# A change to a kernel

A Trainium2 kernel in Tile. Each change is traced through the code before it is run; then its result is given, and at the end why.

## The inputs

From the reference program:

~~~python
D_MODEL = 1024
BATCH = 1
SEQ = 256
DEPTH = 1
ATT_HEADS = 8
ATT_HEAD_DIM = 128
ATT_WIDTH = ATT_HEADS * ATT_HEAD_DIM
MOBA_BLOCK = 256
MOBA_TOPK = 3
Q_CHUNK = 128
ROPE_THETA = 500000.0
ROPE_DIM = ATT_HEAD_DIM // 4
GDN_HEADS = 8
GDN_KDIM = 128
GDN_VDIM = 128
GDN_KWIDTH = GDN_HEADS * GDN_KDIM
GDN_VWIDTH = GDN_HEADS * GDN_VDIM
CONV_WIDTH = 4
GDN_CHUNK = 64
EPS = 1e-6
NEG = -1e30
IN_SPLITS = [ATT_WIDTH, ATT_WIDTH, ATT_WIDTH, ATT_WIDTH,
             GDN_KWIDTH, GDN_KWIDTH, GDN_VWIDTH, GDN_VWIDTH,
             GDN_HEADS, GDN_HEADS,
             D_MODEL, D_MODEL]
IN_COLS = int(sum(IN_SPLITS))
IN_OFFSETS = [int(o) for o in np.cumsum(IN_SPLITS)[:-1]]
PLE_DIM = 256
MLA_HEADS = 8
MLA_NOPE_DIM = 64
MLA_ROPE_DIM = 32
MLA_V_DIM = 64
Q_LORA_RANK = 384
KV_LORA_RANK = 256
SB_HEADS = 8
SB_HEAD_DIM = 64
MLA_WIDTH = MLA_HEADS * MLA_V_DIM
SB_WIDTH = SB_HEADS * SB_HEAD_DIM
MIX_WIDTH = MLA_WIDTH + SB_WIDTH
ROPE_THETA_2 = 10000.0
Q_BLOCK = 128
def setup_inputs(seed=0):
    out = dict(first_inputs(seed))
    for name, value in second_inputs(seed + 1).items():
        if name != "x":
            out[name + "_2"] = value
    return out
def setup_inputs(seed=0):
    import zlib
    import numpy as np
    out = dict(_drawn_inputs(seed))
    spreads = {}
    factors = {'b_router_2': 2.797, 'b_gu_2': 8.0, 'b_dn_2': 8.0, 'g_ple_2': 22.497}
    for name, (base, spread) in spreads.items():
        noise = np.random.default_rng([zlib.crc32(name.encode()), seed]).standard_normal(out[name].shape)
        drawn = base * np.exp(spread * noise) if base else spread * noise
        out[name] = __import__('jax').numpy.asarray(drawn.astype(out[name].dtype))
    for name, factor in factors.items():
        out[name] = (out[name] * factor).astype(out[name].dtype)
    return out
~~~

## The kernel

This version passes the check below. Parts that the changes do not touch are left out, as marked.

~~~python
from contextlib import ExitStack
import concourse.bass as bass
import concourse.tile as tile
from concourse import mybir
from concourse._compat import with_exitstack
F32 = mybir.dt.float32
F32R = mybir.dt.float32r
I32 = mybir.dt.int32
U32 = mybir.dt.uint32
AF = mybir.ActivationFunctionType
ALU = mybir.AluOpType
AX = mybir.AxisListType
P = 128
S = 256
D = 1024
# ... lines 16 to 46 left out
    off, at = {}, 0
# ... lines 48 to 54 left out
def tile_net(ctx: ExitStack, tc: tile.TileContext, a: dict, dbg=None):
    nc = tc.nc
    V, A, G, T, SY = nc.vector, nc.scalar, nc.gpsimd, nc.tensor, nc.sync
    dbg = dbg or {}
    cst = ctx.enter_context(tc.tile_pool(name="cst", bufs=1))
    st = ctx.enter_context(tc.tile_pool(name="st", bufs=1))
    sm = ctx.enter_context(tc.tile_pool(name="sm", bufs=4))
    hres = cst.tile([P, 2, D], F32, name="hres")
    xsrc = a["x"][0].rearrange("(t p) d -> p t d", p=P)
    SY.dma_start(hres[:, 0], xsrc[:, 0])
    cuts = [0, _COFF["iota"][0], _COFF["ones"][0], _CARR.shape[1]]
    ctab = [cst.tile([P, cuts[i + 1] - cuts[i]], F32, name=f"C{i}") for i in range(2)]
    SY.dma_start(ctab[0], a["const"][:, :cuts[1]])
    def cc(k):
        o, n = _COFF[k]
        i = max(i for i in range(3) if cuts[i] <= o)
        return ctab[i][:, o - cuts[i]:o - cuts[i] + n]
    ident = cc("ident")
    RAW, HL = 3, 2
    raws = [(st, "raw", RAW)]
    parts = [(st, HL)]
# ... lines 76 to 82 stand in the diff
            for pool, name, nb in raws:
                if i < nb:
                    break
                i -= nb
# ... lines 87 to 93 stand in the diff
            raw = load(src, kc, n)
        i = count[1] % sum(n_ for _, n_ in parts)
        count[1] += 1
        pool, nb = parts[0] if i < parts[0][1] else parts[1]
        hi = pool.tile([P, 2048], F32R, name="whi", bufs=nb)
        lo = pool.tile([P, 2048], F32R, name="wlo", bufs=nb)
        m = kc * n
        split(hi[:, :m], lo[:, :m], raw[:, :m], by)
        v = lambda t: t[:, :m].rearrange("p (k n) -> p k n", k=kc)
        return v(hi), v(lo)
    def rows_piece(W, i, pool=None):
        nh, k0 = i // 2, (i % 2) * 4
        return load(W[k0 * P:(k0 + 4) * P, nh * 512:(nh + 1) * 512], 4, 512, pool)
    def proj_rows(pp, w, W, xh, xl, evac, raw=(), wide=2, name="pm"):
        pcs = []
        for i in range(4):
            r_ = raw[i] if i < len(raw) else rows_piece(W, i)
# ... lines 111 to 116 left out
                    h_ = w.tile([P, 2, 512], F32R, name="w4")
                    l_ = w.tile([P, 2, 512], F32R, name="w4")
# ... lines 119 to 130 left out
    def proj_tok_g(pp, w, xh, xl, nk, n, evac, raw=None):
        ps = [pp.tile([P, 512], F32, name="pm") for _ in range(2)]
        step = min(nk, 2048 // n)
        for k0 in range(0, nk, step):
            kc = min(step, nk - k0)
# ... lines 136 to 147 left out
    def proj_tok_first(pp, w, xh, xl, n, evac, between, raw=(None, None)):
# ... lines 149 to 152 left out
            ps = pp.tile([P, 512], F32, name="pm")
# ... lines 154 to 161 left out
    def proj_T_g(pp, w, xh, xl, nk, evac, raw=None):
        ps = [pp.tile([P, 512], F32, name="pm") for _ in range(2)]
        for k0 in range(0, nk, 4):
            hi, lo = piece(w[k0 * P:(k0 + 4) * P], 4, 512, raw and raw[k0 // 4])
            for b in range(2):
                for j in range(2):
                    ns = slice((2 * b + j) * P, (2 * b + j + 1) * P)
# ... lines 169 to 180 left out
        for _ in g:
# ... lines 182 to 186 left out
    def together(fill, gens, per=2.5):
        gens = list(gens)
        while True:
# ... lines 190 to 196 left out
            while fill is not None and (t < per or not gens):
# ... lines 198 to 202 left out
                else:
                    gens.append(r)
            if fill is None and not gens:
                return
    class Pool:
        def __init__(self, pool, **bufs):
            self.pool, self.bufs = pool, bufs
        def tile(self, shape, dt, name):
            return self.pool.tile(shape, dt, name=name, bufs=self.bufs[name])
    class Pair:
        def __init__(self, w):
            self.t = [w.tile([P, 4, S], F32R, name="w4") for _ in range(2)]
        def __getitem__(self, key):
            _, c, sl = key if len(key) == 3 else (*key, slice(None))
            return self.t[c // 4][:, c % 4, sl]
# ... lines 218 to 223 stand in the diff
        def __getitem__(self, key):
            return self.p[(key[0], key[1] + self.c0) + tuple(key[2:])]
    def rsqrt(ss, n, scale, eps, name):
        t = sm.tile([P, 16], F32, name="rs_t")
        r = sm.tile([P, 16], F32, name=name)
        V.tensor_scalar(t[:, :n], ss, scale, eps, ALU.mult, ALU.add)
        G.tensor_tensor(r[:, :n], t[:, :n], cc("nhalf")[:, :n], ALU.pow)
        return r
    def transpose(out, in_):
        k = in_.shape[0]
        T.transpose(out, in_, ident[:k, :k])
# ... lines 235 to 238 left out
    def split(hi, lo, src, by=None):
        A.copy(hi, src)
        (by or V).tensor_tensor(lo, src, hi.bitcast(F32), ALU.subtract)
# ... lines 242 to 250 left out
    def norm_T(wk, pm, x, gname, xh, xl, tiles=(0, 1)):
# ... lines 252 to 254 left out
            u = us[t] = wk.tile([P, D], F32, name="w4")
# ... lines 256 to 260 left out
                ps = pm.tile([P, 4, P], F32, name="pm")
# ... lines 262 to 267 left out
    def softmax_T(wk, pm, heads, qT, kT, scale, normalise, res):
        rsum = sm.tile([P, 2, 4], F32, name="sf_r")
        p1 = wk.tile([P, 4, 256], F32, name="w4")
        p0 = wk.tile([P, 4, 256], F32, name="w4")
# ... lines 272 to 278 left out
                ps = pm.tile([P, per, kn], F32, name="pm")
# ... lines 280 to 293 left out
        PT = []
        dst = [wk.tile([P, 4, P], F32, name="w2") for _ in range(3)]
        for i, (pr, k0) in enumerate(((p0, 0), (p1, 0), (p1, P))):
            ps = pm.tile([P, 4, P], F32, name="pm")
# ... lines 298 to 310 left out
    keep = Pool(ctx.enter_context(tc.tile_pool(name="keep", bufs=1)), w4=4)
    ORDER = "01kstvo"
    cp = ctx.enter_context(ExitStack())
    pp = cp.enter_context(tc.tile_pool(name="pp", bufs=4, space=bass.MemoryType.PSUM))
    with ExitStack() as c1:
        wk = c1.enter_context(tc.tile_pool(name="wk", bufs=1))
        pm = c1.enter_context(tc.tile_pool(name="ps", bufs=4, space=bass.MemoryType.PSUM))
# ... lines 318 to 321 left out
        ps = pm.tile([P, P], F32, name="pm")
        transpose(ps[:, :8], v0)
        V.tensor_copy(vT[:, :8], ps[:, :8])
        xh = Pair(w)
        xl = Pair(w)
        norm_T(w, pm, x, "pre_norm_w", xh, xl)
        ctab.append(wk.tile([P, cuts[3] - cuts[2]], F32, name="C2"))
# ... lines 329 to 332 left out
        rows = [("conv_w", 96), ("gdn_norm_w", 1), ("g_cq_2", 3), ("g_ckv_2", 2),
                ("g_out_mla_2", 4), ("g_out_sb_2", 4), ("g_attn_2", 8), ("g_ple_2", 8)]
        vr = wk.tile([P, P], F32, name="vrow1")
        at = 0
        for n, k in rows:
            voff[n] = 8 + at
            src = a[n]
            src = src.rearrange("o t (c p) -> (o t c) p", p=P) if n == "conv_w" else src.rearrange("o (c p) -> (o c) p", p=P)
            SY.dma_start(vr[at:at + k], src)
            at += k
        ps = pm.tile([P, P], F32, name="pm")
# ... lines 344 to 390 left out
            ps = pp.tile([16, 256], F32, name="pm")
# ... lines 392 to 399 left out
            ps = pm.tile([P, 2, 16], F32, name="pm")
# ... lines 401 to 415 left out
            ps = pm.tile([P, 4, 8], F32, name="pm")
# ... lines 417 to 426 left out
        def conv_half(hh, res):
            for i in range(3):
                cv = w.tile([P, 4, S], F32, name="w4")
                def ev(b, ps, i=i, cv=cv):
# ... lines 431 to 452 left out
            ps = pm.tile([P, 4, P], F32, name="pm")
# ... lines 454 to 458 left out
        def gdn_half(hh, cq, ck, cv):
            hs = slice(hh * 4, hh * 4 + 4)
            KQ = [w.tile([P, 4, 2, P], F32, name="w4") for _ in range(2)]
            KT = w.tile([P, 4, S], F32, name="w4")
            vb = w.tile([P, 2, 4, P], F32, name="w4")
            kdec = w.tile([P, 4, P], F32, name="w2")
            MT, QK, TT, Ts = [], [], [], []
            for t in range(2):
                ts = slice(t * P, (t + 1) * P)
                dm = w.tile([P, 4, P], F32, name="w2")
                gl = w.tile([P, 4, P], F32, name="w2")
# ... lines 470 to 499 left out
                mq = w.tile([P, 4, 2, P], F32, name="w4")
                for b in range(2):
                    ps = pm.tile([P, 2, 2, P], F32, name="pm")
# ... lines 503 to 518 left out
            for li, s in enumerate(LEVELS):
                ev = [Ts[t].rearrange("p h (b o s) -> p h b o s", o=2, s=s)[:, :, :, 0] for t in range(2)]
                ys, pss = [], []
                for t in range(2):
                    ps = pm.tile([P, 4, 64], F32, name="pm")
# ... lines 524 to 531 left out
                        ps = pm.tile([P, 4, 64], F32, name="pm")
# ... lines 533 to 537 left out
                    ps = pm.tile([P, 4, 64], F32, name="pm")
# ... lines 539 to 556 left out
            o = w.tile([P, 2, 4, P], F32, name="w4")
# ... lines 558 to 573 left out
            oT = w.tile([P, 4, S], F32, name="w4")
# ... lines 575 to 587 left out
        def attn_proj(hh, tok):
            for i, nm in enumerate("qkv"):
                z = w.tile([P, 2, 4, P], F32, name="w4")
                def ev(t, ps, z=z, nm=nm):
# ... lines 592 to 599 left out
        def attn_half(hh, tok):
            qk = {}
            for nm in "qk":
                d = w.tile([P, 4, S], F32, name="w4")
# ... lines 604 to 610 left out
            PT, _ = res[0]
            oT = w.tile([P, 4, S], F32, name="w4")
# ... lines 613 to 617 left out
            ps = pm.tile([P, 4, P], F32, name="pm")
# ... lines 619 to 623 left out
        def z_half(base, hh, res):
            sz = w.tile([P, 4, S], F32, name="w4")
            def ev(b, ps):
# ... lines 627 to 631 left out
        def gate_half(br, hh, res):
            gt = w.tile([P, 4, S], F32, name="w4")
            def ev(b, ps):
# ... lines 635 to 639 left out
        def fill():
            c0, c1_, t0, t1 = [], [], {}, {}
# ... lines 642 to 661 left out
        mg = [w.tile([P, 4, S], F32, name="w4") for _ in range(2)]
        for br, (sz, wn) in enumerate(((sza, "w_branch_a"), (szb, "w_branch_b"))):
            oh = Pair(w)
# ... lines 665 to 667 left out
            for hh in range(2):
                def ev(b, ps, br=br, hh=hh):
# ... lines 670 to 683 left out
        pnw = w.tile([P, D], F32, name="w4")
        SY.dma_start(pnw, a["post_norm_w"].broadcast_to([P, D]))
        oo = [w.tile([P, D], F32, name="w4") for _ in range(2)]
        ssq = sm.tile([P, 2, 2], F32, name="po_ss")
        def ev(t, nh, ps):
# ... lines 689 to 701 left out
        xh = Pair(keep)
        xl = Pair(keep)
# ... lines 704 to 708 left out
        cq = w.tile([P, 2, 384], F32, name="w4")
        ckv = w.tile([P, 2, 288], F32, name="w4")
# ... lines 711 to 713 left out
        qtok = [w.tile([P, 8, 96], F32, name="w4") for _ in range(2)]
        ktok = [w.tile([P, 8, 96], F32, name="w4") for _ in range(2)]
        vm = w.tile([P, 2, 8, 64], F32, name="w4")
        om = w.tile([P, 2, 8, 64], F32, name="w4")
        osb = w.tile([P, 2, 8, 64], F32, name="w4")
# ... lines 719 to 731 left out
                ps = pm.tile([P, 4, P], F32, name="pm")
# ... lines 733 to 738 left out
        def lora(g):
            def ev(t, ps):
# ... lines 741 to 751 left out
            qT = w.tile([P, 4, S], F32, name="w4")
            kT = w.tile([P, 4, S], F32, name="w4")
            for src, dst in ((qtok, qT), (ktok, kT)):
                for t in range(2):
                    ps = pm.tile([P, 4, P], F32, name="pm")
# ... lines 757 to 764 left out
                ps = pm.tile([P, 4, 64], F32, name="pm")
# ... lines 766 to 773 left out
        def stick(g, qsT, ksT):
            sp0 = w.tile([P, 4, S], F32, name="w4")
            sp1 = w.tile([P, 4, P], F32, name="w2")
            ls0 = w.tile([P, 4, S], F32, name="w4")
            ls1 = w.tile([P, 4, P], F32, name="w2")
            zs = []
            for par in range(2):
                rs = slice(64 * par, 64 * par + 64)
                hs = slice(2 * par, 2 * par + 2)
                z0 = pm.tile([P, 2, S], F32, name="pm")
                z1 = pm.tile([P, 2, P], F32, name="pm")
# ... lines 785 to 805 left out
                ps = pm.tile([P, 2, S], F32, name="pm")
# ... lines 807 to 811 left out
            ps = pm.tile([P, 4, P], F32, name="pm")
# ... lines 813 to 819 left out
            for t in range(2):
                ps = pm.tile([P, 4, 64], F32, name="pm")
                for j in range(4):
                    hs = slice((4 * g + j) * 64, (4 * g + j) * 64 + 64)
# ... lines 824 to 829 left out
        wo, pcs, acc, turned, ready, vs = [], [], [], [], [], []
# ... lines 831 to 838 left out
            ps = pm.tile([P, 4, P], F32, name="pm")
# ... lines 840 to 853 left out
        def out_first():
# ... lines 855 to 861 left out
            acc.extend(pp.tile([P, 512], F32, name="pm") for _ in range(4))
# ... lines 863 to 872 left out
            qsT = w.tile([P, 4, S], F32, name="w4")
            ksT = w.tile([P, 4, S], F32, name="w4")
# ... lines 875 to 885 left out
                    v_ = w.tile([P, 2, 512], F32, name="w4")
# ... lines 887 to 905 left out
    raws += [(raw2, "raw", RAW2), (raw2, "whi", 2), (raw2, "wlo", 2), (st, "whi", HL), (st, "wlo", HL)]
    parts.append((raw2, 2))
    NE = 32
    NJ = 15
    wgu = a["w_gu_2"].rearrange("o e d f -> (o e d) f")
    wdn = a["w_dn_2"].rearrange("o e d f -> (o e d) f")
    def pieces(units):
        for i in range(len(units) + 1):
            if i < len(units):
# ... lines 915 to 931 stand in the diff
            if not r:
                r.append(nc.values_load(ap, engines=[mybir.EngineType.SP], min_val=0, max_val=NE - 1) * D)
            return r[0]
        return row
    with ExitStack() as c3:
        kp = c3.enter_context(tc.tile_pool(name="kp", bufs=1))
        vm_ = kp.tile([P, 2, NE], F32, name="vm_")
        gate = kp.tile([P, 2, NE], F32, name="gate")
        sel = kp.tile([P, 2, NE], F32, name="sel")
        selp = kp.tile([P, 2, NE], F32, name="selp")
        ov = kp.tile([P, NE], F32, name="ov")
        st0 = kp.tile([P, NE], F32, name="st0")
        ce = kp.tile([P, NE], F32, name="ce")
        cnt = kp.tile([P, NE], F32, name="cnt")
        vo = kp.tile([P, 2], F32, name="vo")
        eidi = kp.tile([P, NE], I32, name="eidi")
        vp = kp.tile([P, 2, NE], F32, name="vp")
        gp = kp.tile([P, 2, NE], F32, name="gp")
        o0 = kp.tile([P, NE], F32, name="o0")
        novi = kp.tile([P, 1], I32, name="novi")
        bguT = kp.tile([P, NE, 16], F32, name="bguT")
# ... lines 953 to 958 left out
        def place(i):
            col = lambda x, y: lambda t: (x if i < NS else y)[:, t, i:i + 1]
            bias = lambda: bguT[:, i]
            v = [col(vm_, vp)] + [lambda t: vo[:, t:t + 1]] * (i == DBL)
            return dict(v=v, g=col(gate, gp), bias=lambda: bguT[:, i],
                        row=(lambda: i * D) if i < NS else in_register(eidi[0:1, i:i + 1]))
        def unit(ps_, i):
            return dict(places=ps_, at=i)
        def kind(b):
            return "pair" if len(b["places"]) == 2 else "double" if len(b["places"][0]["v"]) == 2 else "single"
        def rows_of(b):
            return [(v, p["g"]) for p in b["places"] for v in p["v"]]
        with ExitStack() as c4:
            wk = c4.enter_context(tc.tile_pool(name="wk3", bufs=1))
            pm = c4.enter_context(tc.tile_pool(name="pm3", bufs=4, space=bass.MemoryType.PSUM))
            gmo = wk.tile([P, D], F32, name="gmo")
            SY.dma_start(gmo, a["g_moe_2"].broadcast_to([P, D]))
            brt = wk.tile([P, NE], F32, name="brt")
            SY.dma_start(brt, a["b_router_2"].broadcast_to([P, NE]))
            wr = wk.tile([P, 8, NE], F32, name="wr")
            SY.dma_start(wr, a["w_router_2"][0].rearrange("(k p) e -> p k e", p=P))
# ... lines 980 to 988 stand in the diff
                if len(units[-1]["places"]) == 1 and len(units) > 1 and DBL not in (i, i - 1):
                    units[-1]["places"].append(places[i])
                else:
                    units.append(unit([places[i]], i))
            order = pieces(units)
            ready = ahead(order, RAW + RAW2 + 4)
            rr, ut = [], []
            us = [wk.tile([P, D], F32, name="u", bufs=2) for _ in range(2)]
            uTs = [wk.tile([P, 8, P], F32, name="uT", bufs=2) for _ in range(2)]
            ssq = sm.tile([P, 2, 2], F32, name="po_ss")
            def turn(t, b):
                hs = slice(b * 512, b * 512 + 512)
                V.tensor_tensor(us[t][:, hs], hres[:, t, hs], gmo[:, hs], ALU.mult)
                ps = pm.tile([P, 4, P], F32, name="pm")
                for j in range(4):
                    transpose(ps[:, j], us[t][:, (4 * b + j) * P:(4 * b + j + 1) * P])
                A.copy(uTs[t][:, 4 * b:4 * b + 4], ps)
                sq = wk.tile([P, 512], F32, name="sq")
                A.activation(sq, hres[:, t, hs], AF.Square, accum_out=ssq[:, t, b:b + 1])
                if b:
                    s1 = sm.tile([P, 1], F32, name="po_s1")
                    V.tensor_tensor(s1, ssq[:, t, 0:1], ssq[:, t, 1:2], ALU.add)
                    rr.append(rsqrt(s1, 1, 1.0 / D, EPS, "n_r"))
            def choose(t):
                lg = lgs[t]
                ps = pm.tile([P, NE], F32, name="pm")
                for k in range(8):
                    T.matmul(ps, uTs[t][:, k], wr[:, k], start=k == 0, stop=k == 7)
                V.scalar_tensor_tensor(lg, ps, rr[t][:, :1], brt, ALU.mult, ALU.add)
                i8 = wk.tile([P, 8], U32, name="i8", bufs=2)
                f8 = wk.tile([P, 8], F32, name="f8", bufs=2)
                V.max(m8[t], lg)
                V.max_index(i8, m8[t], lg)
                V.tensor_copy(f8, i8)
# ... lines 1023 to 1032 stand in the diff
                for t in range(2):
                    out_part(t, nh, *rest[nh], 4)
                    o = hres[:, t, nh * 512:nh * 512 + 512]
                    V.tensor_tensor(o, o, acc[2 * t + nh], ALU.add)
                    late.append((t, nh))
                    if len(late) > 1:
                        turn(*late.pop(0))
            turn(*late.pop(0))
            if "h2" in dbg:
                SY.dma_start(dbg["h2"].rearrange("(t p) d -> p t d", p=P), hres)
# ... lines 1043 to 1045 left out
            ps = pm.tile([P, 3, NE], F32, name="pm")
# ... lines 1047 to 1054 left out
            for t in range(2):
                ut.append(keep.tile([P, D], F32, name="w4"))
                A.activation(ut[t], us[t], AF.Copy, scale=rr[t][:, :1])
        def gates():
            for t in range(2):
                nm = kp.tile([P, 1], F32, name="nm", bufs=2)
# ... lines 1061 to 1064 left out
                sg = kp.tile([P, 1], F32, name="sg", bufs=2)
# ... lines 1066 to 1085 left out
        def changes():
            V.tensor_scalar(n0, o0, -1.0, 1.0, ALU.mult, ALU.add)
            for src, dst, own in ((vm_, vp, vo), (gate, gp, None)):
                x2 = kp.tile([P, 2, NE], F32, name="x2")
                V.tensor_tensor(x2, src, bm(o0, 2), ALU.mult)
                e = kp.tile([P, 2], F32, name="e", bufs=2)
                V.tensor_reduce(e, x2, AX.X, ALU.add)
                V.tensor_tensor(dst, src, bm(n0, 2), ALU.mult)
                for t in range(2):
                    V.scalar_tensor_tensor(dst[:, t], o0, src[:, t, DBL:DBL + 1], dst[:, t], ALU.mult, ALU.add)
                V.tensor_copy(dst[:, :, DBL], e)
# ... lines 1097 to 1103 stand in the diff
            V.tensor_tensor(x3, bc(o0, 16), bm(bguT[:, DBL], NE), ALU.mult)
            V.tensor_tensor(bguT, bguT, bc(n0, 16), ALU.mult)
            V.tensor_tensor(bguT, bguT, x3, ALU.add)
            V.tensor_copy(bguT[:, DBL], e)
            yield
        def overflow():
            V.tensor_scalar(ov, cnt, 64.0, None, ALU.is_gt)
            V.tensor_tensor(st0, ov, o0, ALU.mult)
            V.scalar_tensor_tensor(ov, cnt, 128.0, ov, ALU.is_gt, ALU.add)
            V.scalar_tensor_tensor(ov, cnt, 192.0, ov, ALU.is_gt, ALU.add)
            V.tensor_tensor(ov, ov, st0, ALU.subtract)
            cs = [ce, kp.tile([P, NE], F32, name="cs")]
            V.tensor_copy(cs[1], ov)
            for i in range(5):
# ... lines 1118 to 1120 left out
                V.tensor_tensor(d_[:, n:], s_[:, n:], s_[:, :NE - n], ALU.add)
# ... lines 1122 to 1126 left out
        wk = c3.enter_context(tc.tile_pool(name="wk4", bufs=1))
        ph = c3.enter_context(tc.tile_pool(name="ph", bufs=4, space=bass.MemoryType.PSUM))
        pm = c3.enter_context(tc.tile_pool(name="pm4", bufs=4, space=bass.MemoryType.PSUM))
        def gather(b):
            vs = [v for v, _ in rows_of(b)]
            nb = len(vs)
# ... lines 1133 to 1137 left out
            n = nb * 64
            yield
            for z in range(2):
                ps = pm.tile([P, 4, P], F32, name="pm")
                for c_ in range(4):
                    ds_ = slice((4 * z + c_) * P, (4 * z + c_ + 1) * P)
                    for t in range(2):
                        T.matmul(ps[:, c_, :n], ut[t][:, ds_], dd[:, t, :nb], start=t == 0, stop=t == 1)
                A.copy(b["xs"][:, 4 * z:4 * z + 4, :n], ps[:, :, :n])
                yield
        def scatter_rows(b):
            dg = wk.tile([P, 2, 2, 64], F32, name="dg", bufs=1)
            rs = rows_of(b)
            for t in range(2):
                for i, (v, g) in enumerate(rs):
                    n = 3 - len(rs)
                    V.tensor_scalar(dg[:, t, i:i + n], bm(iota, n), v(t), g(t), ALU.is_equal, ALU.mult)
            yield
# ... lines 1156 to 1164 stand in the diff
            n = 1 if kd == "single" else 2
            m = 8 // n
            for z in range(n):
                gl = []
# ... lines 1169 to 1180 stand in the diff
                        bi = bi[:, :, :, None].broadcast_to([P, m, 2, 64])
                        V.tensor_tensor(g.rearrange("p c (e s) -> p c e s", e=2), ps.rearrange("p c (e s) -> p c e s", e=2), bi, ALU.add)
                    else:
                        V.tensor_tensor(g, ps, bc(b["places"][0]["bias"]()[:, cs], 64 * n), ALU.add)
                    if i:
                        V.tensor_scalar(g, g, 7.0, -7.0, ALU.min, ALU.max)
# ... lines 1187 to 1220 stand in the diff
            def refill():
                while len(ready) < slots() - 1 - len(held):
                    r = ahead_or_none(order)
                    if r is None:
                        return
                    ready.append(r)
            def nxt():
                if not ready:
# ... lines 1229 to 1236 stand in the diff
                        continue
                    for i in range(2):
                        if kd == "pair":
                            c_, w_, zz = chunk, ws[i], z
                            first, last = c_ == 0, c_ == nchunks - 1
                        else:
                            c_ = chunk + i
                            w_, zz = (ws[i], z) if len(ws) == 2 else (ws[0], z + i)
                            first, last = c_ < 2, c_ >= nchunks - 2
                        T.matmul(o[64 * i:64 * i + 64], x(i, c_), w_[:, zz, sl], start=first, stop=last)
            chores = []
            def chore():
                while chores:
                    try:
                        next(chores[0])
                        return
                    except StopIteration:
                        chores.pop(0)
            def flush():
                while chores:
                    chore()
            def after(i):
                chores.extend(f(held) for f in more.get(i, ()))
            for _ in gather(units[0]):
                pass
            after(-1)
            if n > 1:
                chores.append(gather(units[1]))
            done = []
            for i in range(n + 1):
                if i < n:
                    b = units[i]
                    kd = kind(b)
                    xs = b["xs"]
                    x = lambda h, c_: xs[:, c_] if h is None else xs[:, c_, 64 * h:64 * h + 64] if kd == "pair" else xs[:, c_, :64]
                    hp = [ph.tile([P, 512], F32, name="ph") for _ in range(4)]
# ... lines 1273 to 1288 stand in the diff
                            chore()
                    chores.append(scatter_rows(b))
                if i:
                    b = units[i - 1]
                    kd = kind(b)
                    act = b["act"]
                    m = 8 // len(act)
                    half = lambda t_, c_: t_[:, c_ % m]
                    x = lambda h, c_: (half(act[c_ // m], c_) if h is None else
                                       half(act[c_ // m], c_)[:, 64 * h:64 * h + 64] if kd == "pair" else half(act[c_ // m], c_))
                    yp = [pm.tile([P, 512], F32, name="pm") for _ in range(2)]
                    for q in range(4):
# ... lines 1301 to 1335 stand in the diff
        def blocks(held):
            nov.append(nc.values_load(novi[0:1, 0:1], min_val=0, max_val=NJ))
            yield
        def further():
            every = raws[:]
            raws[:] = raws[:1]
            count[0] = 0
            with tc.If(nov[0] > 0):
                with tc.For_i(0, nov[0]) as jv:
                    ji = wk.tile([P, 2], I32, name="ji")
                    cur = wk.tile([P, 2, 2], F32, name="cur")
                    oh = wk.tile([P, NE], F32, name="oh")
                    x1 = wk.tile([P, NE], F32, name="x1")
                    bs = wk.tile([P, 2], F32, name="bs")
                    jf = wk.tile([P, 1], F32, name="jf")
                    V.tensor_copy(jf, iota16[:, bass.ds(jv, 1)])
                    V.tensor_scalar(x1, st0, jf, None, ALU.is_le)
                    V.scalar_tensor_tensor(oh, ce, jf, x1, ALU.is_gt, ALU.mult)
                    V.tensor_scalar(x1, st0, jf, -64.0, ALU.subtract, ALU.mult)
                    V.scalar_tensor_tensor(x1, o0, 64.0, x1, ALU.mult, ALU.add)
                    V.tensor_scalar(x1, x1, 65.0, None, ALU.add)
                    V.tensor_tensor(x1, x1, oh, ALU.mult)
                    V.tensor_reduce(bs[:, 0:1], x1, AX.X, ALU.add)
                    V.tensor_tensor(x1, oh, iota32, ALU.mult)
                    V.tensor_reduce(bs[:, 1:2], x1, AX.X, ALU.add)
                    V.tensor_copy(ji, bs)
                    for t in range(2):
                        V.tensor_tensor(x1, oh, selp[:, t], ALU.mult)
                        V.tensor_reduce(cur[:, 0, t:t + 1], x1, AX.X, ALU.add)
                        V.tensor_tensor(x1, oh, gate[:, t], ALU.mult)
                        V.tensor_reduce(cur[:, 1, t:t + 1], x1, AX.X, ALU.add)
                    V.tensor_scalar(cur[:, 0], cur[:, 0], bs[:, 0:1], None, ALU.subtract)
                    ej = nc.values_load(ji[0:1, 1:2], engines=[mybir.EngineType.SP], min_val=0, max_val=NE - 1)
# ... lines 1369 to 1375 stand in the diff
        pv = []
        def embed(held):
            held.append(1)
            w_ = load(a["w_ple_proj_2"][0], 2, D)
            pt = wk.tile([P, 2, 256], F32, name="sw", bufs=4)
            nc.gpsimd.dma_start(pt, a["p_2"][0, 0].rearrange("(t p) d -> p t d", p=P))
            ps = pm.tile([P, 2, 2, P], F32, name="pm")
            for t in range(2):
                for k in range(2):
                    transpose(ps[:, k, t], pt[:, t, k * P:(k + 1) * P])
            pT = wk.tile([P, 2, S], F32, name="sw", bufs=4)
# ... lines 1387 to 1399 stand in the diff
        last = run(units, order, ready, {-1: first, 2: [biases], 4: [blocks], len(units) - 3: [embed]})
        if "h3" in dbg:
            SY.dma_start(dbg["h3"].rearrange("(t p) d -> p t d", p=P), hres)
            return
        count[1] = 0
        gate_w = [rows_piece(a["w_ple_gate_2"][0], i, big) for i in range(4)]
        gate_w[0] = piece(None, 4, 512, gate_w[0])
        further()
# ... lines 1408 to 1415 stand in the diff
            s1 = sm.tile([P, 1], F32, name="po_s1")
            V.tensor_tensor(s1, ssq[:, t, 0:1], ssq[:, t, 1:2], ALU.add)
            return rsqrt(s1, 1, 1.0 / D, EPS, "n_r")
        for t in range(2):
            ts = slice(t * P, (t + 1) * P)
            drain(combine(last, (t,)))
            for b in range(2):
                ps = pm.tile([P, 4, P], F32, name="pm")
                for j in range(4):
                    transpose(ps[:, j], hres[:, t, (4 * b + j) * P:(4 * b + j + 1) * P])
                uT = wk.tile([P, 4, P], F32, name="sw", bufs=4)
                V.tensor_tensor(uT, ps, bc(vecs("g_ple_2", 4 * b, 4), P), ALU.mult)
                split(xh.part(4 * b, 4, ts), xl.part(4 * b, 4, ts), uT)
            for b in range(2):
                sg = wk.tile([P, 512], F32, name="sw", bufs=4)
                A.activation(sg, hres[:, t, b * 512:b * 512 + 512], AF.Square, accum_out=ssq[:, t, b:b + 1])
            rr.append(total(t))
            for i in ((1, 2), (3,))[t]:
                gate_w[i] = piece(None, 4, 512, gate_w[i])
        ssq = sm.tile([P, 2, 2], F32, name="po_ss")
        og = {}
        def ev(t, nh, ps):
            ns = slice(nh * 512, nh * 512 + 512)
# ... lines 1439 to 1445 stand in the diff
            V.tensor_tensor(og[nh], o, gf[:, ns], ALU.mult)
            if nh == 0:
                return
            r = total(t)
            for b in range(2):
                o = og[b]
                if b:
                    V.tensor_scalar(o, o, r[:, :1], None, ALU.mult)
                else:
                    A.activation(o, o, AF.Copy, scale=r[:, :1])
                SY.dma_start(a["out"][0, t * P:(t + 1) * P, b * 512:b * 512 + 512], o)
        proj_rows(ph, None, None, xh, xl, ev, gate_w, 4, "ph")
_INS = ["x", "pre_norm_w", "w_in", "conv_w", "a_log", "dt_bias", "gdn_norm_w", "w_branch_a", "w_branch_b", "w_out",
        "post_norm_w", "p_2", "positions_2", "w_in_2", "g_attn_2", "g_cq_2", "w_uq_2", "g_ckv_2", "w_ukv_2",
        "g_out_mla_2", "g_out_sb_2", "w_o_2", "g_moe_2", "w_router_2", "b_router_2", "w_gu_2", "b_gu_2", "w_dn_2",
        "b_dn_2", "g_ple_2", "w_ple_gate_2", "w_ple_proj_2", "g_final_2"]
# ... lines 1462 to 1476 left out
~~~

## The check

Each version is built for the chip and then run in the instruction-level simulator with its race detector on. The run must end, and the outputs must be finite and agree with the reference within bounds. A version can fail by a data race, a semaphore race, a deadlock, NaN or inf, wrong values, a read of memory that it has not written, or a refusal by the build. The simulator fills memory that was never written with NaN and refuses most reads of bytes that still belong to an earlier tile. Tile gives a tile its slot at its first write; tiles of one tag take their slots in the order in which the code first writes them, while other ready work may be reordered; a deadlock over slots is found when the kernel is built.

## Change 1, to the kernel above

~~~diff
--- before.py
+++ after.py
@@ -76,7 +76,7 @@
     count = [0, 0]
     def slots():
         return sum(n_ for _, _, n_ in raws)
-    def load(src, kc, n, pool=None):
+    def load(src, kc, n, pool=None, rows="(k p) n -> p k n"):
         if pool is None:
             i = count[0] % slots()
             count[0] += 1
@@ -87,7 +87,7 @@
         else:
             (pool, nb), name = pool, "raw"
         raw = pool.tile([P, 2048], F32, name=name, bufs=nb)
-        SY.dma_start(raw[:, :kc * n].rearrange("p (k n) -> p k n", k=kc), src.rearrange("(k p) n -> p k n", p=P))
+        SY.dma_start(raw[:, :kc * n].rearrange("p (k n) -> p k n", k=kc), src.rearrange(rows, p=P))
         return raw
     def piece(src, kc, n, raw=None, by=None):
         if raw is None:
@@ -218,6 +218,14 @@
         def part(self, c0, n, sl=slice(None)):
             assert c0 // 4 == (c0 + n - 1) // 4
             return self.t[c0 // 4][:, c0 % 4:c0 % 4 + n, sl]
+    class Room:
+        def __init__(self):
+            t = st.tile([P, 2048], F32R, name="raw", bufs=RAW)
+            self.t = t.rearrange("p (c s) -> p c s", c=8)
+        def __getitem__(self, key):
+            return self.t[key]
+        def part(self, c0, n, sl=slice(None)):
+            return self.t[:, c0:c0 + n, sl]
     class View:
         def __init__(self, pair, c0):
             self.p, self.c0 = pair, c0
@@ -915,17 +923,17 @@
                 rs = [p["row"]() for p in units[i]["places"]]
                 for k in range(8):
                     for r in rs:
-                        yield wgu[bass.ds(r + k * P, P)], 1, 2 * D
+                        yield wgu[bass.ds(r + k * P, P)], 1, 2 * D, "(k p) n -> p k n"
             if i:
                 rs = [p["row"]() for p in units[i - 1]["places"]]
                 for q in range(4):
                     for r in rs:
-                        yield wdn[bass.ds(r + q * 2 * P, 2 * P)], 2, D
+                        yield wdn[bass.ds(r + q * 2 * P, 2 * P)], 2, D, "(p k) n -> p k n"
     def ahead_or_none(order):
-        for src, kc, m in order:
-            return load(src, kc, m), kc, m
+        for src, kc, m, rows in order:
+            return load(src, kc, m, None, rows), kc, m
     def ahead(order, n, pool=None):
-        return [(load(src, kc, m, pool), kc, m) for src, kc, m in (next(order) for _ in range(n))]
+        return [(load(src, kc, m, pool, rows), kc, m) for src, kc, m, rows in (next(order) for _ in range(n))]
     def in_register(ap):
         r = []
         def row():
@@ -980,9 +988,9 @@
             sums = wk.tile([P, 2, P], F32, name="sums")
             SY.dma_start(sums, a["const"][:, cuts[2]:cuts[2] + 2 * P].rearrange("p (a b) -> p a b", a=2))
             ones, ustr = sums[:, 0], sums[:, 1]
-            brs = [wk.tile([P, P], F32, name="br", bufs=4) for _ in range(4)]
-            for g in range(4):
-                SY.dma_start(brs[g], a["b_gu_2"][0].rearrange("e (c p) -> (e c) p", p=P)[g * P:(g + 1) * P])
+            brs = [wk.tile([P, 2 * P], F32, name="br", bufs=2) for _ in range(2)]
+            for g in range(2):
+                SY.dma_start(brs[g], a["b_gu_2"][0].rearrange("e (q f) -> (e q) f", f=2 * P)[g * P:(g + 1) * P])
             places = [place(i) for i in range(NE)]
             units = [unit(places[:1], 0)]
             for i in range(1, NE):
@@ -1023,10 +1031,11 @@
                 V.tensor_scalar(sel[:, t], iota32, f8[:, 0:1], None, ALU.is_equal)
                 for k in range(1, 4):
                     V.scalar_tensor_tensor(sel[:, t], iota32, f8[:, k:k + 1], sel[:, t], ALU.is_equal, ALU.add)
-            for g in range(4):
-                ps = pm.tile([P, P], F32, name="pm")
-                transpose(ps, brs[g])
-                A.copy(bguT[:, g * 8:(g + 1) * 8].rearrange("p e c -> p (e c)"), ps)
+            for g in range(2):
+                ps = pm.tile([P, 2, P], F32, name="pm")
+                for k in range(2):
+                    transpose(ps[:, k], brs[g][:, k::2])
+                A.copy(bguT[:, g * 16:(g + 1) * 16].rearrange("p e (q k) -> p k (e q)", k=2), ps)
             late = []
             rest.append(piece(None, 4, 512, wo[3]))
             for nh in range(2):
@@ -1097,7 +1106,7 @@
                 if own:
                     V.tensor_scalar(own, e, -64.0, None, ALU.add)
                 yield
-            x3 = wk.tile([P, NE, 16], F32, name="y", bufs=2)
+            x3 = wk.tile([P, NE, 16], F32, name="sw", bufs=4)
             V.tensor_tensor(x3, bguT, bc(o0, 16), ALU.mult)
             e = kp.tile([P, 16], F32, name="e16")
             V.tensor_reduce(e, x3.rearrange("p e c -> p c e"), AX.X, ALU.add)
@@ -1156,9 +1165,10 @@
             ps = pm.tile([P, 2, P], F32, name="pm")
             for t in range(2):
                 transpose(ps[:, t], dg[:, t].rearrange("p a s -> p (a s)"))
-            dgT = wk.tile([P, 2, P], F32, name="dgT", bufs=3)
-            A.copy(dgT, ps)
-            b["dg"] = dgT
+            b["oh"] = wk.tile([P, 2, P], F32R, name="ohT", bufs=3)
+            b["gs"] = wk.tile([P, 1], F32, name="gs", bufs=3)
+            V.tensor_scalar(b["oh"], ps, 0.0, None, ALU.is_gt)
+            V.tensor_reduce(b["gs"], ps.rearrange("p t k -> p (t k)"), AX.X, ALU.add)
             yield
         def activation(b):
             kd = kind(b)
@@ -1169,12 +1179,16 @@
                 for i in range(2):
                     ps = pm.tile([P, m, 64 * n], F32, name="pm")
                     for c_ in range(m):
-                        h = b["hs"][i][:, (z * m + c_) * P:(z * m + c_ + 1) * P]
+                        q, k = (z * m + c_) // 2, c_ % 2
+                        h = b["hs"][i][:, q * 2 * P + k:(q + 1) * 2 * P:2]
                         if n == 1:
                             T.matmul(ps[:, c_], h, cc("fold"), start=True, stop=True)
                         else:
                             transpose(ps[:, c_], h)
-                    g = wk.tile([P, m, 64 * n], F32, name="sw", bufs=4)
+                    gl.append(ps)
+                for i in range(2):
+                    ps = gl[i]
+                    g = gl[i] = wk.tile([P, m, 64 * n], F32, name="sw", bufs=4)
                     cs = slice(i * 8 + z * m, i * 8 + z * m + m)
                     if kd == "pair":
                         bi = bguT[:, b["at"]:b["at"] + 2, cs].rearrange("p e c -> p c e")
@@ -1187,34 +1201,39 @@
                     else:
                         V.tensor_scalar(g, g, 7.0, None, ALU.min)
                         A.activation(g, g, AF.Silu, scale=1.702)
-                    gl.append(g)
-                    yield
                 g, l = gl
                 V.scalar_tensor_tensor(g, l, 1.0, g, ALU.add, ALU.mult)
                 act = wk.tile([P, m, 64 * n], F32, name="act", bufs=4)
                 A.activation(act, g, AF.Copy, scale=1 / 1.702)
                 b["act"].append(act)
                 yield
-        def combine(bs, tiles=(0, 1)):
-            ys, dgs = [b["y"] for b in bs], [b["dg"] for b in bs]
+        def gated(b, yp, room):
+            b["y"] = yh, yl = [wk.tile([P, D], F32R, name=nm, bufs=nb) for nm, nb in (room or (("yh", 1), ("yl", 1)))]
+            for n_ in range(2):
+                ns = slice(n_ * 512, n_ * 512 + 512)
+                A.activation(yh[:, ns], yp[n_], AF.Copy, scale=b["gs"])
+                V.scalar_tensor_tensor(yl[:, ns], yp[n_], b["gs"], yh[:, ns].bitcast(F32), ALU.mult, ALU.subtract)
+        def combine(b, tiles=(0, 1)):
             for t in tiles:
+                pss = [pm.tile([P, 512], F32, name="pm") for _ in range(2)]
                 for nh in range(2):
                     ns = slice(nh * 512, nh * 512 + 512)
-                    ps = pm.tile([P, 512], F32, name="pm")
-                    for i, (y, dg) in enumerate(zip(ys, dgs)):
-                        T.matmul(ps, dg[:, t], y[:, ns], start=i == 0, stop=i == len(ys) - 1)
-                    o = hres[:, t, ns]
-                    V.tensor_tensor(o, o, ps, ALU.add)
-                    yield
+                    for i, y in enumerate(b["y"]):
+                        T.matmul(pss[nh], b["oh"][:, t], y[:, ns], start=i == 0, stop=i == 1)
+                for nh in range(2):
+                    o = hres[:, t, nh * 512:nh * 512 + 512]
+                    V.tensor_tensor(o, o, pss[nh], ALU.add)
+                yield
         def bias_of(ev):
-            br = wk.tile([P, 512], F32, name="sw", bufs=4)[:16, :P]
-            SY.dma_start(br, a["b_gu_2"][0].rearrange("e (c p) -> e c p", p=P)[bass.ds(ev, 1)].rearrange("o c p -> (o c) p"))
-            ps = pm.tile([P, 16], F32, name="pm")
-            transpose(ps, br)
+            br = wk.tile([P, 512], F32, name="sw", bufs=4)[:8, :2 * P]
+            SY.dma_start(br, a["b_gu_2"][0].rearrange("e (q f) -> e q f", f=2 * P)[bass.ds(ev, 1)].rearrange("o q f -> (o q) f"))
+            ps = pm.tile([P, 2, 8], F32, name="pm")
+            for k in range(2):
+                transpose(ps[:, k], br[:, k::2])
             bi = wk.tile([P, 16], F32, name="bie")
-            V.tensor_copy(bi, ps)
+            V.tensor_copy(bi.rearrange("p (q k) -> p k q", k=2), ps)
             return bi
-        def run(units, order, ready, more=None):
+        def run(units, order, ready, more=None, room=None):
             more = more or {}
             n = len(units)
             held = []
@@ -1229,8 +1248,9 @@
                     ready.extend(ahead(order, 1))
                 raw, kc, m = ready.pop(0)
                 return raw[:, :kc * m].rearrange("p (k n) -> p k n", k=kc)
-            def products(kd, outs, chunk, x, ws, z, nchunks):
-                for j, o in enumerate(outs):
+            def products(kd, outs, chunk, x, ws, z, nchunks, js=(0, 1)):
+                for j in js:
+                    o = outs[j]
                     sl = slice(j * 512, j * 512 + 512)
                     if kd == "double":
                         T.matmul(o, x(None, chunk), ws[0][:, z, sl], start=chunk == 0, stop=chunk == nchunks - 1)
@@ -1273,16 +1293,17 @@
                     k = 0
                     while k < 8:
                         ws = [nxt() for _ in range(1 if kd == "double" else 2)]
-                        products(kd, hp, k, x, ws, 0, 8)
+                        for j in (0, 2):
+                            products(kd, hp, k, x, ws, 0, 8, (j, j + 1))
+                            if j:
+                                refill()
+                            chore()
                         k += 2 if kd == "single" else 1
-                        refill()
-                        for _ in range(3 if kd == "single" else 2):
-                            chore()
                     flush()
                     b["act"] = []
                     b["hs"] = [wk.tile([P, D], F32, name="hs", bufs=2) for _ in range(2)]
-                    for j in range(4):
-                        A.copy(b["hs"][j // 2][:, j % 2 * 512:j % 2 * 512 + 512], hp[j])
+                    for j in (0, 2, 1, 3):
+                        (V.tensor_copy if j // 2 else A.copy)(b["hs"][j // 2][:, j % 2 * 512:j % 2 * 512 + 512], hp[j])
                     chores.append(activation(b))
                     if i == n - 1:
                         while len(b["act"]) < (1 if kd == "single" else 2):
@@ -1301,35 +1322,37 @@
                         ws = [nxt() for _ in b["places"]]
                         for z in range(0, 2, 2 if kd == "single" else 1):
                             products(kd, yp, 2 * q + z, x, ws, z, 8)
+                            chore()
                         refill()
-                        for _ in range(2):
+                        if i == n:
                             chore()
-                    b["y"] = wk.tile([P, D], F32, name="y", bufs=2)
-                    for n_ in range(2):
-                        A.copy(b["y"][:, n_ * 512:n_ * 512 + 512], yp[n_])
+                    while "gs" not in b:
+                        chore()
+                    gated(b, yp, room)
                     if i == n:
                         done.append(b)
                     else:
-                        chores.append(combine([b]))
+                        chores.append(combine(b))
                 if i + 2 < n:
                     chores.append(gather(units[i + 2]))
                 after(i)
             flush()
-            return done
+            return done[0]
         def biases(held):
-            bdn = wk.tile([P, D], F32, name="y", bufs=2)
-            nc.gpsimd.dma_start(bdn[:NE], a["b_dn_2"][0])
-            yield
-            gT = wk.tile([P, 2, P], F32, name="dgT", bufs=3)
+            gT = wk.tile([P, 2, P], F32, name="gT")
+            bdn = [wk.tile([P, 512], F32, name="sw", bufs=4) for _ in range(2)]
+            for nh in range(2):
+                nc.gpsimd.dma_start(bdn[nh][:NE], a["b_dn_2"][0][:, nh * 512:nh * 512 + 512])
             ps = pm.tile([P, 2, P], F32, name="pm")
             for t in range(2):
                 transpose(ps[:NE, t], gate[:, t])
             V.tensor_copy(gT[:NE], ps[:NE])
-            for t in range(2):
-                for nh in range(2):
+            yield
+            for nh in range(2):
+                for t in range(2):
                     ns = slice(nh * 512, nh * 512 + 512)
                     ps = pm.tile([P, 512], F32, name="pm")
-                    T.matmul(ps, gT[:NE, t], bdn[:NE, ns], start=True, stop=True)
+                    T.matmul(ps, gT[:NE, t], bdn[nh][:NE], start=True, stop=True)
                     V.tensor_tensor(hres[:, t, ns], hres[:, t, ns], ps, ALU.add)
                     yield
         nov = []
@@ -1369,7 +1392,7 @@
                     bi = bias_of(ej)
                     one = [unit([dict(row=lambda: ej * D, v=[lambda t: cur[:, 0, t:t + 1]],
                                       g=lambda t: cur[:, 1, t:t + 1], bias=lambda: bi)], 0)]
-                    for _ in combine(run(one, pieces(one), [])):
+                    for _ in combine(run(one, pieces(one), [], None, (("hs", 2), ("hs", 2)))):
                         pass
             raws[:] = every
         big = raw2, RAW2
@@ -1387,13 +1410,13 @@
             V.tensor_copy(pT, ps.rearrange("p k t q -> p k (t q)"))
             w_ = w_[:, :2 * D].rearrange("p (k n) -> p k n", k=2)
             yield
-            pv.append(wk.tile([P, 2, D], F32, name="pv"))
+            pv.extend(keep.tile([P, D], F32, name="w4") for _ in range(2))
             for t in range(2):
                 for nh in range(2):
                     ps = pm.tile([P, 512], F32, name="pm")
                     for k in range(2):
                         T.matmul(ps, pT[:, k, t * P:(t + 1) * P], w_[:, k, nh * 512:nh * 512 + 512], start=k == 0, stop=k == 1)
-                    A.copy(pv[0][:, t, nh * 512:nh * 512 + 512], ps)
+                    A.copy(pv[t][:, nh * 512:nh * 512 + 512], ps)
                     yield
             held.pop()
         first = [lambda held, g=g: g() for g in (chosen, gates, changes, overflow)]
@@ -1408,8 +1431,8 @@
         count[1] = 1
         gf = wk.tile([P, D], F32, name="xs", bufs=2)
         SY.dma_start(gf, a["g_final_2"][None, :].broadcast_to([P, D]))
-        xh = Pair(keep)
-        xl = Pair(keep)
+        xh = Room()
+        xl = Room()
         ssq = sm.tile([P, 2, 2], F32, name="po_ss")
         rr = []
         def total(t):
@@ -1439,7 +1462,7 @@
             o = hres[:, t, ns]
             sg = wk.tile([P, 512], F32, name="sw", bufs=4)
             A.activation(sg, ps, AF.Sigmoid, scale=rr[t][:, :1])
-            V.tensor_tensor(sg, sg, pv[0][:, t, ns], ALU.mult)
+            V.tensor_tensor(sg, sg, pv[t][:, ns], ALU.mult)
             V.tensor_tensor(o, o, sg, ALU.add)
             A.activation(sg, o, AF.Square, accum_out=ssq[:, t, nh:nh + 1])
             og[nh] = wk.tile([P, D], F32, name="hs", bufs=2)[:, :512]
~~~

### Trace

**Step 1, the hunks.**
- `load` takes a rearrange string `rows`.
- `Room` is a [P,8,256] F32R view of an `st` tile, tag `raw`, 3 slots.
- `pieces` yields 4-tuples, and `wdn` is read as `(p k)`.
- `brs` becomes two [P,256] tiles. `bguT` is filled from stride-2 transposes.
- `x3` moves from tag `y` to `sw`.
- `scatter_rows` yields `ohT` (F32R, 3) and `gs` (3) instead of `dgT`.
- `activation` reads `hs` at stride 2 and holds two `pm` tiles at once.
- `gated` is new, with tags `yh` and `yl` of 1 slot each. `combine` uses two `pm` tiles.
- `bias_of` has the new layout.
- `products` takes `js`, and chores now run between half chunks.
- `biases` uses `gT` and two `sw` tiles.
- `further` passes `room` with `hs` twice.
- `pv` moves to `keep`/`w4`. The final `xh`, `xl` are `Room`s.

**Step 2, tuples.** The printed consumers of `order` are `ahead_or_none`, `ahead` and `nxt` through `ahead`. The first two unpack four items. `embed` and `rows_piece` call `load` with the default string. All agree.

**Step 3, down-weight permutation.** `"(p k) n -> p k n"` on 256 rows puts row `q*256 + 2p + k` at partition p, block k. The activation takes `q * 2 * P + k:(q + 1) * 2 * P:2`. For chunk 0 that is columns 0,2,…,254; for chunk 1 it is 1,3,…,255; for chunk 7 it is 769,…,1023. Each has 128 elements, and partition p of chunk 2q+k is column `q*256+2p+k`. `products` uses chunk `2 * q + z` with `w_[:, zz, sl]`, zz = z (or z+i for single, chunk+i). The contraction pairs equal rows.

**Step 4, bias.** `e (q f) -> (e q) f` with f = 256 gives 32·8 = 256 rows, two groups of 128. Transposing `[:, k::2]` puts f = 2p+k on partition p. The target `p e (q k) -> p k (e q)` has e stride 16 and q stride 2 with count 8, so the pair merges at stride 2. Index 2q+k with q = 4i+q' is 8i+2q'+k, which is what `cs` selects. `bias_of` does the same with 8 rows and a [P,2,8] PSUM tile. The offsets step only along the free dimension.

**Step 5, one-hot and gate.** After the transpose, partition = slot and free = token. Can a sum over 256 tokens mix gates? One position belongs to one token of an expert, so a row has one nonzero entry or none. `is_gt` 0 gives the one-hot, and an empty row gets gs = 0 on a finite y. For single, `n = 3 - len(rs)` = 2 copies the 64 slots into both halves. Each half of y is a partial sum and takes the same gate; the one-hot adds both halves. yh is gs·yp rounded to F32R, and yl is the remainder computed against `yh[:, ns].bitcast(F32)`. This is the form of `split`, and one-hot products lose nothing more. `yl` has one PSUM tensor input, within the Trainium skill's limit of one PSUM tensor input per VectorE instruction.

**Step 6, same-bank access.** In `gated`, ScalarE and VectorE both read yp[n_]. VectorE also reads yh, which that ScalarE instruction writes, so the two cannot overlap. The hp copies by the two engines use different tiles, hence different banks. In `scatter_rows` both readers are VectorE.

**Step 7, `pm` slots.** There are four. In a down loop yp holds two, and both are first written by the first `products` call before any chore. `activation` then takes two and releases them within its step; `combine` likewise; `scatter_rows`, `gather` and `biases` hold one at a time. The maximum is 4 and no chore keeps a PSUM tile over a yield, so no slot waits on later code.

**Step 8, `yh`/`yl` with one slot: does `gated` for the next unit come before the previous `combine` ends?** For i < n, `flush()` in the up section runs `combine(units[i-2])` dry before `gated`. At i = n there is no up section. Iteration n-1 left at most the end of `activation`, `scatter_rows` (two steps) and `combine` (two steps). The last down loop makes at least 4·(1+1) = 8 `chore()` calls, so all reads of the old y are emitted before `gated`. For `while "gs" not in b`, `scatter_rows(b)` is queued ahead, so the loop ends.

**Step 9, loop in `further`.** The last unit's yh, yl and oh stay live over it. The loop's run uses `hs` twice for y. Its own two `hs` tiles are last read by `activation`, which ends before the down loop (`while len(b["act"])`). `ohT` has 3 slots, with two live. `gs` fits as well.

**Step 10, raw ring.** A chore now runs while ws is still in use. Even if `embed` loaded in such a chore, ready would hold slots−3 and ws two: slots−1 live, plus this one = slots. The position it takes was loaded a full ring earlier and is already consumed. `refill` comes after the second half, so no load precedes readers of its slot.

**Step 11, `keep` and `Room`.** `w4` has 4 slots. The early xh/xl Pairs filled them; `ut` took two, still read by `gather` in `further`; `pv` takes the other two, and the last Pairs no longer ask for any. The two Rooms take two of three `st` `raw` slots after `further()`; the gate weights sit in `raw2` and whi/wlo, so no later load wants them. 8·256 = 2048 fits. `part` is written for both tiles before `proj_rows` reads. Its index lines are left out; a (slice, chunk, slice) key works on the view.

**Step 12, `sw` and space.** `x3` is 32·16 = 512 words, one `sw` tile. `biases` holds two and `activation` two, in separate chores, at most 4. SBUF shrinks: `pv` 8 KiB leaves `wk`, `gT` adds 1 KiB, yh/yl replace the two y tiles and `ohT` replaces `dgT`. `bdn[nh][:NE]` is loaded whole on 32 partitions before its matmul.

**Step 13, weighing.** No fault follows from the printed lines. The riskiest new access is the single `yh`/`yl` slot at the last unit, closed by the extra `if i == n: chore()` and the count of eight. What remains is builder treatment of stride-2 slices and hidden lines. The forecast is a pass.

Verdict before the run: it passes the check (chance of passing: 81 in 100).

### Result

The version passed the check. It also gave the right result on a Trainium2 chip.

## Why change 1 passed

A near version deadlocked:

~~~text
DeadlockException: Deadlock detected!
Tile yh_10530 (needed by I-10328, BassTileConditionalBlock from kernel.py::1366) is waiting for a slot of tag 'yh' (without tag= or offset=, a tile's tag is its name) of pool 'wk4' (bufs=1); all of that tag's slots are held by yh_10310.
If the tiles on a line above must be live at the same time, raise bufs= for their tag or give some of them another tag.
  line 1496, in kernel: with tile.TileContext(nc) as tc:
~~~

From that version to this one:

~~~diff
--- before.py
+++ after.py
@@ -1208,6 +1208,6 @@
                 b["act"].append(act)
                 yield
-        def gated(b, yp):
-            b["y"] = yh, yl = [wk.tile([P, D], F32R, name=nm, bufs=1) for nm in ("yh", "yl")]
+        def gated(b, yp, room):
+            b["y"] = yh, yl = [wk.tile([P, D], F32R, name=nm, bufs=nb) for nm, nb in (room or (("yh", 1), ("yl", 1)))]
             for n_ in range(2):
                 ns = slice(n_ * 512, n_ * 512 + 512)
@@ -1234,5 +1234,5 @@
             V.tensor_copy(bi.rearrange("p (q k) -> p k q", k=2), ps)
             return bi
-        def run(units, order, ready, more=None):
+        def run(units, order, ready, more=None, room=None):
             more = more or {}
             n = len(units)
@@ -1329,5 +1329,5 @@
                     while "gs" not in b:
                         chore()
-                    gated(b, yp)
+                    gated(b, yp, room)
                     if i == n:
                         done.append(b)
@@ -1393,5 +1393,5 @@
                     one = [unit([dict(row=lambda: ej * D, v=[lambda t: cur[:, 0, t:t + 1]],
                                       g=lambda t: cur[:, 1, t:t + 1], bias=lambda: bi)], 0)]
-                    for _ in combine(run(one, pieces(one), [])):
+                    for _ in combine(run(one, pieces(one), [], None, (("hs", 2), ("hs", 2)))):
                         pass
             raws[:] = every
~~~

The riskiest place is the loop in `further`. There `run` executes while the y of the last ordinary unit is still live, because `drain(combine(last, (t,)))` comes only after `further()`. With the default `(("yh", 1), ("yl", 1))`, the loop's `gated` would ask for the single `yh` slot that the last unit holds. Its release depends on a combine that the code places after the loop.

The near version's message shows this: `yh_10530`, needed by a `BassTileConditionalBlock`, waits for a slot of `yh` (bufs=1) held by `yh_10310`. The message names only the tile, but the holder is the last unit's y: tiles of one tag are first written in code order, and that is the `yh` written just before the loop's. The differing lines are only the `room` argument and its use.

Here `run(one, pieces(one), [], None, (("hs", 2), ("hs", 2)))` sends both y tiles to tag `hs`. The loop's own two `hs` tiles are read by `activation`. With `i == n - 1` at i = 0, `while len(b["act"]) < (1 if kd == "single" else 2)` emits those reads before the down section, so both slots can be freed.

The deciding rule comes from the message: with bufs=1, two tiles of the tag that must be live at the same time cannot both get a slot, and the build stops.

The trace in hindsight. Step 9 decided it: it saw that the last unit's `yh`, `yl` stay live over the loop, and that the `hs` tiles are finished before the loop's y takes their slots. Step 13 ranked another place, the last ordinary unit, as riskiest; the near run shows step 9's place was the one that broke.

Recounted: at least 4·(1+1) = 8 chore calls, 8·32 = 256 bias rows and four `pm` slots all hold.

Step 11 leaned on left-out lines for the indexing in `proj_rows`, and said so; the pass settles that and the stride-2 slices in the build. The reported chip result covers the chip.

To carry over. When a tile's tag has one slot and the function that writes it is called again inside a conditional loop, check whether the earlier tile is still read after the loop. If tiles of another tag are reused instead, check that their last reads are issued before the new writes.
